# A change to a kernel

A Trainium2 kernel in Tile for eight cores. Each change is traced through the code before it is run; then its result is given, and at the end why.

## The inputs

From the reference program:

~~~python
D_MODEL = 1024
BATCH = 1
SEQ = 256
DEPTH = 2
CHUNK = 64
HEAD_DIM = 64
SSM_WIDTH = D_MODEL // 4
ATT_WIDTH = (D_MODEL - SSM_WIDTH) // 2
RET_WIDTH = D_MODEL - SSM_WIDTH - ATT_WIDTH
ATT_HEADS = ATT_WIDTH // HEAD_DIM
RET_HEADS = RET_WIDTH // HEAD_DIM
IN_COLS = 3 * ATT_WIDTH + 4 * RET_WIDTH + SSM_WIDTH
ATT_LEFT_CHUNKS = 8
ATT_BAND = (ATT_LEFT_CHUNKS + 1) * CHUNK
REL_CLIP = 256
ROPE_BASE = 10000.0
SSM_GROUP = 16
SSM_GROUPS = SSM_WIDTH // SSM_GROUP
SSM_STATE = 64
PEER_HEADS = 8
PEER_TOPK = 16
PEER_NKEYS = 128
PEER_QDIM = 256
PEER_N = PEER_NKEYS * PEER_NKEYS
PEER_BLOCK = 128
EPS = 1e-6
kernel_name = 'hybrid_streaming_encoder_block'
~~~

## The kernel

This version passes the check below. Parts that the changes do not touch are left out, as marked.

~~~python
import math
import numpy as np
import concourse.bass as bass
from concourse import mybir
BF = mybir.dt.bfloat16
F32 = mybir.dt.float32
U32 = mybir.dt.uint32
AL = mybir.AluOpType
AF = mybir.ActivationFunctionType
AX = mybir.AxisListType
GROUP = [list(range(8))]
EPS = 1e-6
HEAD_SLOTS = (0, 2, 3, 4, 6, 7)
CAND = ((0, 0, 1, 16), (16, 1, 3, 8), (40, 4, 4, 3), (52, 8, 8, 1))
MAGIC = float(1.5 * 2 ** 23)
TWO_PI = 6.283185
def input_shard_spec():
    e = ("core_a", "core_b", "hbm")
    return {
        "x": (None, e, None),
        "ssm_lambda_re": (None, e, None),
        "ssm_lambda_im": (None, e, None),
# ... lines 23 to 48 left out
    sel = np.zeros((48, 3, 240), np.float32)
# ... lines 50 to 53 left out
def kernel(tc, ins, outs, dbg=None):
    nc = tc.nc
    V, S, P, T, SP = nc.vector, nc.scalar, nc.gpsimd, nc.tensor, nc.sync
# ... lines 57 to 61 left out
    pid = SP.partition_id()
    hsel = (pid * 3) // 4
    cp = tc.sbuf_pool(name="const", bufs=1)
    wk = tc.sbuf_pool(name="work", bufs=1)
    pp = tc.psum_pool(name="ps", bufs=6)
    pu = tc.psum_pool(name="pu", bufs=2)
    E = mybir.EngineType
    with cp as cp, wk as wk, pp as pp, pu as pu, tc.manual_schedule(engines={E.PE, E.DVE, E.Activation, E.SP}):
        def ps_tile(shape, dt=F32, name="ps"):
            n = int(np.prod(shape[1:]))
            t = pp.tile([128, 2048 // mybir.dt.size(dt)], dt, name=name, tag="ps")
            a = t[0:shape[0], 0:n]
            if len(shape) == 3:
                a = a.rearrange("p (a b) -> p a b", a=shape[1])
            elif len(shape) == 4:
                a = a.rearrange("p (a b c) -> p a b c", a=shape[1], b=shape[2])
            return a
        def exchange(dst, src, mode, pat):
            with tc.collective(replica_groups=GROUP, shared_outs=[dst], sems=1) as cc:
                (r,) = cc.sems
                inc = cc.remote_dma_broadcast_einops(dst, src, remote_sem=r, **{mode: pat})
                cc.wait_inc(r, inc, acquire=[dst])
        idf = cp.tile([128, 128], F32, name="idf")
        idb = cp.tile([128, 128], BF, name="idb")
        P.memset(idf[:], 0.0)
        P.affine_select(out=idf[:], in_=idf[:], compare_op=AL.not_equal, fill=1.0, base=0,
                        pattern=[[-1, 128]], channel_multiplier=1)
        rowc = wk.tile([8, 128], BF, name="rowc", tag="snd")
        S.dma_start(out=rowc[:], in_=ins["c"][0].rearrange("(k p) -> k p", p=128))
        xs = cp.tile([128, 256], F32, name="xs0")
        xb = cp.tile([128, 256], BF, name="xb")
        for q in range(4):
            (S if q % 2 else SP).dma_start(out=xb[32 * q:32 * q + 32, :], in_=ins["x"][0][:, q * 256:(q + 1) * 256])
        rows = wk.tile([44, 128], BF, name="rows", tag="snd2")
        lamr = cp.tile([2, 3, 128], BF, name="lamr")
        ldt2 = cp.tile([2, 2], BF, name="ldt2")
        drow = cp.tile([2, 32], BF, name="drow")
        P.dma_start(out=lamr[:, 0, :], in_=ins["ssm_lambda_re"].rearrange("l g p -> l (g p)"))
        P.dma_start(out=lamr[:, 1, :], in_=ins["ssm_lambda_im"].rearrange("l g p -> l (g p)"))
        P.dma_start(out=ldt2[:], in_=ins["ssm_log_dt"][:, :])
        P.dma_start(out=drow[:], in_=ins["ssm_d"][:, :])
        braw = cp.tile([128, 2, 2, 16], BF, name="braw")
        cn = cp.tile([32, 2, 2, 128], BF, name="cn")
        P.memset(cn[:], 0.0)
        for ri, nm in enumerate(("ssm_b_re", "ssm_b_im")):
            P.dma_start(out=braw[:, :, ri, :], in_=ins[nm].rearrange("l g p c -> (g p) l c"))
        for ri, nm in enumerate(("ssm_c_re", "ssm_c_im")):
            for g in range(2):
                P.dma_start(out=cn[16 * g:16 * g + 16, :, ri, 64 * g:64 * g + 64], in_=ins[nm][:, g].rearrange("l c p -> c l p"))
        def wada_src(l):
            return ins["w_ada"][l].rearrange("(k p) c -> p k c", p=128)
        def load_wada_a(l):
            wa = wk.tile([128, 8, 768], BF, name=f"wa{l}", tag="wa")
            for k in range(0, 8, 4):
                SP.dma_start(out=wa[:, k:k + 4, 0:256], in_=wada_src(l)[:, k:k + 4, 0:2048][:, :, bass.ds(pid * 256, 256)])
            return wa
        def load_wada_b(l, wa, gate=None):
            if gate is not None:
                V.tensor_copy(wa[0:1, 0, 256:257], gate)
            for k in range(0, 8, 2):
                SP.dma_start(out=wa[:, k:k + 2, 256:768], in_=wada_src(l)[:, k:k + 2, 2048:6144][:, :, bass.ds(pid * 512, 512)])
        def load_win(l, gate=None):
            wt = cp.tile([128, 8, 608], BF, name=f"wt{l}", tag="wt", bufs=1)
            if gate is not None:
                V.tensor_copy(wt[0:1, 0, 448:449], gate)
            w = ins["w_in"][l].rearrange("(k p) c -> p k c", p=128)
            def sec(dst, base):
                SP.dma_start(out=wt[:, :, dst:dst + 64], in_=w[:, :, base:base + 384][:, :, bass.ds(hsel * 64, 64)])
            SP.dma_start(out=wt[:, :, 448:480], in_=w[:, :, 2688:2944][:, :, bass.ds(pid * 32, 32)])
            for dst, base in ((128, 1152), (192, 1536), (0, 0), (64, 384), (256, 768), (320, 1920), (384, 2304)):
                sec(dst, base)
            return wt
        def swap_win(wt):
            sv = wt[:, :, 128:256].rearrange("p k (s h j) -> p k s h j", s=2, h=2)
            dv = wt[:, :, 480:608].rearrange("p k (s h j) -> p k s h j", s=2, h=2)
            for h in range(2):
                S.copy(dv[:, :, :, h, :], sv[:, :, :, 1 - h, :])
        rels = {}
        def load_rel(l):
            rr = wk.tile([128, 256], BF, name=f"rr{l}", tag="rr", bufs=1)
            b = ins["rel_bias"][l][bass.ds(hsel, 1), 129:385]
            src = bass.AP(b.tensor, b.offset, [[1, 128], [1, 256]], runtime_checks=b.runtime_checks)
            SP.dma_start(out=rr[:], in_=src)
            rels[l] = rr
        relb = []
        def make_rel(l):
            bt = cp.tile([128, 384], F32, name=f"bt{l}")
            f = rels[l][:]
            st = f.ap[0][0]
            def rev(off, n):
                return bass.AP(f.tensor, f.offset + off, [[st, 128], [-1, n]])
            S.copy(bt[:, 0:128], rev(127, 128))
            S.copy(bt[:, 128:384], rev(255, 256))
            P.memset(bt[0:64, 64:128], -1e30)
            P.memset(bt[0:64, 320:384], -1e30)
            relb.append(bt)
        wa0 = load_wada_a(0)
        for l in range(2):
            SP.dma_start(out=rows[6 * l:6 * l + 2, :],
                         in_=ins["b_ada"][l, 0:2048][bass.ds(pid * 256, 256)].rearrange("(k p) -> k p", p=128))
            SP.dma_start(out=rows[6 * l + 2:6 * l + 6, :],
                         in_=ins["b_ada"][l, 2048:6144][bass.ds(pid * 512, 512)].rearrange("(k p) -> k p", p=128))
        SP.dma_start(out=rows[12:28, :], in_=ins["norm_mix"].rearrange("l (k p) -> (l k) p", p=128))
        SP.dma_start(out=rows[28:44, :], in_=ins["norm_ffn"].rearrange("l (k p) -> (l k) p", p=128))
        wts = [load_win(0)]
        rot = cp.tile([128, 2, 256], F32, name="rot")
        dec = cp.tile([128, 384], F32, name="dec")
        def load_tabs(gate):
            V.tensor_copy(rot[0:1, 0, 0:1], gate)
            SP.dma_start(out=rot[:], in_=rot_d[:, :, :])
            load_rel(0)
            SP.dma_start(out=dec[:], in_=dec_d[:, :, :].rearrange("h p c -> p h c")[:, bass.ds(hsel, 1), :])
            load_small()
            SP.dma_start(out=selr[:], in_=sel_d[:, :, :])
        rowm = cp.tile([16, 128], BF, name="rowm")
        sel = cp.tile([48, 3, 240], BF, name="sel")
        fnb = cp.tile([128, 256], BF, name="fnb")
        def load_small():
            for l in range(2):
                o = 8 * l
                SP.dma_start(out=rowm[o:o + 6, 0:64], in_=ins["merge_gain"][l][0:384].rearrange("(k p) -> k p", p=64))
                SP.dma_start(out=rowm[o:o + 6, 64:128], in_=ins["merge_gain"][l][384:768].rearrange("(k p) -> k p", p=64))
                SP.dma_start(out=rowm[o + 6:o + 8, :], in_=ins["merge_gain"][l][768:1024].rearrange("(k p) -> k p", p=128))
        selr = wk.tile([48, 3, 240], F32, name="selr", tag="z1")
        def load_late():
            for q in range(4):
                SP.dma_start(out=fnb[32 * q:32 * q + 32, :],
                             in_=ins["final_norm"][q * 256:(q + 1) * 256].unsqueeze(0).broadcast_to([32, 256]))
        nhalf = cp.tile([128, 8], F32, name="nhalf")
        P.memset(nhalf[:], -0.5)
        onesb = cp.tile([128, 1], BF, name="onesb")
        P.memset(onesb[:], 1.0)
        trow = cp.tile([128, 256], F32, name="trow")
        P.iota(trow[:], [[1, 256]], base=0, channel_multiplier=0, allow_small_or_imprecise_dtypes=True)
        V.tensor_copy(idb[:], idf[:])
        sblk = cp.tile([128, 128], F32, name="sblk")
        V.tensor_reduce(out=sblk[:, 0:32], in_=idf[:].rearrange("p (q t) -> p t q", q=4), axis=AX.X, op=AL.add)
        V.tensor_scalar(out=sblk[:, 0:32], in0=sblk[:, 0:32], scalar1=1.0 / 1024, scalar2=None, op0=AL.mult)
        for q in range(1, 4):
            V.tensor_copy(sblk[:, 32 * q:32 * q + 32], sblk[:, 0:32])
        def load_wout(l, gate=None):
            wo = cp.tile([128, 8, 1024], BF, name=f"wo{l}", tag="wo", bufs=1)
            w = ins["w_out"][l]
            wr = w[0:768, :].rearrange("(s n p) c -> s p n c", p=64, s=2)
            wg = wk.tile([32, 8, 512], BF, name=f"wg{l}", tag="wg")
            if gate is not None:
                V.tensor_copy(wg[0:1, 0, 0:1], gate)
            SP.dma_start(out=wg[:], in_=ins["w_glu"][l].rearrange("(r p) c -> p r c", p=32))
            for n in range(2):
                SP.dma_start(out=wo[:, 6 + n, :], in_=w[768 + 128 * n:896 + 128 * n, :])
            for s in range(2):
                for n in range(0, 6, 2):
                    SP.dma_start(out=wo[64 * s:64 * s + 64, n:n + 2, :], in_=wr[s, :, n:n + 2, :])
            return wo, wg
        def scale_wout(l, wo):
            for k in range(6, 8):
                V.tensor_scalar(out=wo[:, k, :], in0=wo[:, k, :], scalar1=colm[:, 8 * l + k:8 * l + k + 1],
                                scalar2=None, op0=AL.mult)
        def load_wq(l):
            wq = cp.tile([128, 8, 256], BF, name=f"wq{l}", tag="wqh", bufs=1)
            src = ins["peer_w_q"][l].rearrange("(k p) c -> p k c", p=128)
            for k in range(0, 8, 4):
                SP.dma_start(out=wq[:, k:k + 4, :], in_=src[:, k:k + 4, :])
            sk = wk.tile([128, 2, 128], BF, name="sk", tag="sk")
            SP.dma_start(out=sk[:], in_=ins["peer_subkeys"][l][0].rearrange("s k d -> k s d"))
            return wq, sk
        def prep_sk(l, sk):
            skT = cp.tile([128, 2, 128], BF, name=f"skT{l}", tag="skT", bufs=1)
            pt = pu.tile([128, 8, 128], BF, name="pt", tag="pu")
            for i in range(2):
                T.transpose(pt[:, i, :], sk[:, i, :], idb[:])
            S.copy(skT[:], pt[:, 0:2, :])
            return skT
        def bulk(dst, i, src):
            if i % 3 == 2:
                SP.dma_start(out=dst[0:64, i, :], in_=src[0:64])
                SP.dma_start(out=dst[64:128, i, :], in_=src[64:128])
            else:
                SP.dma_start(out=dst[:, i, :], in_=src)
        class UStream:
            def __init__(self, l, auto):
                self.l, self.q, self.nd, self.nt, self.uT, self.auto, self.land = l, [], 0, 0, None, auto, None
            def dma(self, gate=None):
                if self.auto:
                    self.auto -= 1
                    ur = wk.tile([128, 1024], BF, name="ur", tag="ur", bufs=3)
                    if gate is not None:
                        V.tensor_copy(ur[0:1, 0:1], gate)
                    SP.dma_start(out=ur[:], in_=ins["peer_u"][self.l][self.nd * 128:(self.nd + 1) * 128, :])
                    self.q.append(ur[:])
                    self.nd += 1
            live = False
            def pre(self, gate):
                self.live = True
                for n in range(3):
                    self.dma(gate if n == 0 else None)
            def landing(self, gate, n):
                if self.land is None:
                    self.land = cp.tile([128, 16, 1024], BF, name=f"ul{self.l}", tag="vt", bufs=1)
                if gate is not None:
                    V.tensor_copy(self.land[0:1, self.nd, 0:1], gate)
                for _ in range(n):
                    i = self.nd
                    bulk(self.land, i, ins["peer_u"][self.l][i * 128:(i + 1) * 128, :])
                    self.q.append(self.land[:, i, :])
                    self.nd += 1
            def step(self, engs):
                for e in engs:
                    if self.uT is None:
                        self.uT = cp.tile([128, 16, 8, 128], BF, name=f"uT{self.l}", tag="uT", bufs=1)
                    ur = self.q.pop(0)
                    pt = pu.tile([128, 8, 128], BF, name="pt", tag="pu")
                    for k in range(8):
                        T.transpose(pt[:, k, :], ur[:, k * 128:(k + 1) * 128], idb[:])
                    if e == "v":
                        V.tensor_copy(self.uT[:, self.nt, :, :], pt[:])
                    elif e == "s":
                        S.copy(self.uT[:, self.nt, :, :], pt[:])
                    else:
                        V.tensor_copy(self.uT[:, self.nt, 0:5, :], pt[:, 0:5, :])
                        S.copy(self.uT[:, self.nt, 5:8, :], pt[:, 5:8, :])
                    self.nt += 1
                    if self.live:
                        self.dma()
        def load_v(l, gate):
            vt = cp.tile([128, 16, 1024], BF, name=f"vt{l}", tag="vt", bufs=1)
            V.tensor_copy(vt[0:1, 0, 0:1], gate)
            src = ins["peer_v"][l].rearrange("(i p) c -> p i c", p=128)
            for i in range(16):
                bulk(vt, i, src[:, i, :])
            return vt
        us0 = UStream(0, 4)
        cps = ps_tile([128, 8], BF)
        T.transpose(cps, rowc[:], idb[0:8, 0:8])
        ccol = cp.tile([128, 2, 8], F32, name="ccol")
        V.tensor_copy(ccol[:, 0, :], cps)
        S.activation(ccol[:, 1, :], ccol[:, 0, :], AF.Tanh, scale=0.5)
        V.tensor_scalar(out=ccol[:, 1, :], in0=ccol[:, 1, :], scalar1=0.5, scalar2=0.5, op0=AL.mult, op1=AL.add)
        cond = cp.tile([128, 8], BF, name="cond")
        V.tensor_tensor(out=cond[:], in0=ccol[:, 1, :], in1=ccol[:, 0, :], op=AL.mult)
        V.tensor_copy(xs[:], xb[:])
        cols = cp.tile([128, 44], F32, name="cols")
        def make_cols():
            cp2 = ps_tile([128, 44], BF)
            T.transpose(cp2, rows[:], idb[0:44, 0:44])
            V.tensor_copy(cols[:], cp2)
        wk1 = cp.tile([1, 2], F32, name="wk1")
        def warm_gelu():
            S.activation(wk1[:, 0:1], nhalf[0:1, 0:1], AF.Gelu_apprx_tanh)
        def mod_mm(l, wa, part):
            c0, n = ((0, 2), (2, 4))[part]
            pm = ps_tile([128, n])
            for k in range(8):
                for t in range(n):
                    T.matmul(pm[:, t:t + 1], lhsT=wa[:, k, (c0 + t) * 128:(c0 + t + 1) * 128], rhs=cond[:, k:k + 1],
                             start=(k == 0 and t == 0), stop=(k == 7), skip_group_check=True)
            mc = cp.tile([128, n], F32, name=f"mc{l}{part}")
            V.tensor_tensor(out=mc[:], in0=pm, in1=cols[:, 6 * l + c0:6 * l + c0 + n], op=AL.add)
            ma = cp.tile([128, 8, n], F32, name=f"ma{l}{part}")
            exchange(ma[:], mc[:], "repeat", "R p f -> S p R f")
            return ma[:].rearrange("p r f -> p (r f)")
        def mod_ab1(l, m):
            a = cp.tile([128, 8], F32, name=f"a1{l}")
            V.scalar_tensor_tensor(out=a[:], in0=m[:, 8:16], scalar=1.0, in1=cols[:, 12 + 8 * l:20 + 8 * l],
                                   op0=AL.add, op1=AL.mult)
            return dict(A1=a[:], B1=m[:, 0:8])
        def mod_ab2(l, m):
            a = cp.tile([128, 8], F32, name=f"a2{l}")
            V.scalar_tensor_tensor(out=a[:], in0=m[:, 16:24], scalar=1.0, in1=cols[:, 28 + 8 * l:36 + 8 * l],
                                   op0=AL.add, op1=AL.mult)
            mods[l].update(A2=a[:], B2=m[:, 8:16])
        def mod_g(l, m, gi):
            o = (0, 24)[gi]
            gb = wk.tile([128, 2, 4, 32], F32, name="gb", tag="gb")
            P.tensor_copy(gb[:], m[:, o:o + 8].rearrange("p (q b) -> p b q", b=2).unsqueeze(3).broadcast_to([128, 2, 4, 32]))
            def fin():
                gp = ps_tile([128, 2, 128])
                for b in range(2):
                    T.matmul(gp[:, b, :], lhsT=gb[:, b].rearrange("p q t -> p (q t)"), rhs=idf[:], start=True, stop=True)
                g = cp.tile([128, 256], F32, name=f"g{l}{gi}", tag=f"g{gi}", bufs=1)
                S.copy(g[:], gp.rearrange("p b f -> p (b f)"))
                mods[l][f"G{gi + 1}"] = g
            return fin
        colm = cp.tile([128, 16], F32, name="colm")
        mgain = []
        def merge_cols():
            cpm = ps_tile([128, 16], BF)
            T.transpose(cpm, rowm[:], idb[0:16, 0:16])
            S.copy(colm[:], cpm)
            for l in range(2):
                mgt = cp.tile([128, 8], F32, name=f"mgain{l}")
                P.memset(mgt[:], 0.0)
                for a, b, n in ((0, 0, 1), (2, 1, 3), (6, 4, 2)):
                    P.tensor_copy(mgt[:, a:a + n], colm[:, 8 * l + b:8 * l + b + n])
                mgain.append(mgt)
        def frac(dst, src, tmp, eng):
            eng.tensor_scalar(out=tmp, in0=src, scalar1=MAGIC, scalar2=MAGIC, op0=AL.add, op1=AL.subtract)
            eng.tensor_tensor(out=dst, in0=src, in1=tmp, op=AL.subtract)
        ssmw = {}
        sc = cp.tile([128, 16, 2], F32, name="sc")
        dt_, mag, th, fr, t0, t1, sn, cs, den, nr, fre, fim, nfim, tq = [sc[:, j, :] for j in range(14)]
        dcol = cp.tile([32, 2], F32, name="dcol")
        def ssm_scalars():
            V.tensor_copy(lamr[:, 2, :].rearrange("l (g p) -> l g p", g=2), ldt2[:].unsqueeze(2).broadcast_to([2, 2, 64]))
            lps = ps_tile([128, 4, 2], BF)
            for j in range(3):
                T.transpose(lps[:, j, :], lamr[:, j, :], idb[0:2, 0:2])
            T.transpose(lps[0:32, 3, :], drow[:], idb[0:2, 0:2])
            lam = cp.tile([128, 3, 2], F32, name="lam")
            V.tensor_copy(lam[:], lps[:, 0:3, :])
            V.tensor_copy(dcol[:], lps[0:32, 3, :])
            lr, li = lam[:, 0, :], lam[:, 1, :]
            S.activation(dt_, lam[:, 2, :], AF.Exp)
            V.tensor_tensor(out=t0, in0=lr, in1=dt_, op=AL.mult)
            S.activation(mag, t0, AF.Exp)
            V.tensor_tensor(out=th, in0=li, in1=dt_, op=AL.mult)
            V.tensor_scalar(out=th, in0=th, scalar1=1.0 / (2 * math.pi), scalar2=None, op0=AL.mult)
            frac(fr, th, t1, V)
            yield
            S.activation(sn, fr, AF.Sin, scale=TWO_PI)
            V.tensor_scalar(out=tq, in0=fr, scalar1=0.25, scalar2=None, op0=AL.add)
            frac(cs, tq, t1, V)
            S.activation(cs, cs, AF.Sin, scale=TWO_PI)
            V.tensor_tensor(out=sn, in0=sn, in1=mag, op=AL.mult)
            V.tensor_tensor(out=cs, in0=cs, in1=mag, op=AL.mult)
            V.tensor_scalar(out=nr, in0=cs, scalar1=-1.0, scalar2=None, op0=AL.add)
            V.tensor_tensor(out=den, in0=lr, in1=lr, op=AL.mult)
            V.tensor_tensor(out=t1, in0=li, in1=li, op=AL.mult)
            V.tensor_tensor(out=den, in0=den, in1=t1, op=AL.add)
            V.reciprocal(den, den)
            V.tensor_tensor(out=t0, in0=nr, in1=lr, op=AL.mult)
            V.tensor_tensor(out=t1, in0=sn, in1=li, op=AL.mult)
            V.tensor_tensor(out=t0, in0=t0, in1=t1, op=AL.add)
            V.tensor_tensor(out=fre, in0=t0, in1=den, op=AL.mult)
            V.tensor_tensor(out=t0, in0=sn, in1=lr, op=AL.mult)
            V.tensor_tensor(out=t1, in0=nr, in1=li, op=AL.mult)
            V.tensor_tensor(out=t0, in0=t0, in1=t1, op=AL.subtract)
            V.tensor_tensor(out=fim, in0=t0, in1=den, op=AL.mult)
            V.tensor_scalar(out=nfim, in0=fim, scalar1=-1.0, scalar2=None, op0=AL.mult)
        def gate(dst, src):
            V.tensor_copy(dst, src)
        def ssm_table(l):
            ph = wk.tile([128, 256], F32, name="ph", tag="junk")
            pr = wk.tile([128, 256], F32, name="pr", tag="c1")
            ct = cp.tile([128, 256], F32, name=f"ct{l}")
            ss = cp.tile([128, 2, 256], F32, name=f"ss{l}")
            V.tensor_scalar(out=ph[:], in0=trow[:], scalar1=fr[:, l:l + 1], scalar2=None, op0=AL.mult)
            frac(ph[:], ph[:], pr[:], V)
            V.tensor_scalar(out=ct[:], in0=ph[:], scalar1=0.25, scalar2=None, op0=AL.add)
            frac(ct[:], ct[:], pr[:], V)
            S.activation(ss[:, 0, :], ph[:], AF.Sin, scale=-TWO_PI)
            S.activation(ss[:, 1, :], ph[:], AF.Sin, scale=TWO_PI)
            yield
            S.activation(ct[:], ct[:], AF.Sin, scale=TWO_PI)
            bb = wk.tile([128, 2, 32], BF, name="bb", tag="bb")
            P.memset(bb[:], 0.0)
            bt_ = wk.tile([128, 2, 16], F32, name="bt_", tag="bt_")
            V.tensor_scalar(out=bt_[:, 0, :], in0=braw[:, l, 1, :], scalar1=nfim[:, l:l + 1], scalar2=None, op0=AL.mult)
            V.tensor_scalar(out=bt_[:, 1, :], in0=braw[:, l, 0, :], scalar1=fim[:, l:l + 1], scalar2=None, op0=AL.mult)
            for ri in range(2):
                for g in range(2):
                    s = slice(64 * g, 64 * g + 64)
                    V.scalar_tensor_tensor(out=bb[s, ri, 16 * g:16 * g + 16], in0=braw[s, l, ri, :], scalar=fre[s, l:l + 1],
                                           in1=bt_[s, ri, :], op0=AL.mult, op1=AL.add)
            ssmw[l] = (ct, ss, bb)
        def ssm_mats(l):
            ct, ss, bb = ssmw[l]
            bps = ps_tile([32, 2, 128], BF)
            for ri in range(2):
                T.transpose(bps[:, ri, :], bb[:, ri, :], idb[:])
            bT = cp.tile([32, 2, 128], BF, name=f"bT{l}")
            V.tensor_copy(bT[:], bps)
            cps2 = ps_tile([128, 2, 32], BF)
            for ri in range(2):
                T.transpose(cps2[:, ri, :], cn[:, l, ri, :], idb[0:32, 0:32])
            cT = cp.tile([128, 4, 32], BF, name=f"cT{l}")
            for j, (ri, sg_) in enumerate(((0, 1.0), (0, -1.0), (1, -1.0), (1, 1.0))):
                V.tensor_scalar(out=cT[:, j, :], in0=cps2[:, ri, :], scalar1=sg_, scalar2=None, op0=AL.mult)
            dd = cp.tile([32, 32], BF, name=f"dd{l}")
            V.tensor_scalar(out=dd[:], in0=idf[0:32, 0:32], scalar1=dcol[:, l:l + 1], scalar2=None, op0=AL.mult)
            ssmw[l] = (ct, ss, mag[:, l:l + 1], bT, cT, dd)
        def rstd_of(x):
            junk = wk.tile([128, 256], F32, name="junk", tag="junk")
            ssum = wk.tile([128, 1], F32, name="ssum", tag="ssum", bufs=2)
            S.activation(junk[:], x, AF.Square, accum_out=ssum[:])
            mp = ps_tile([128, 1])
            T.matmul(mp, lhsT=sblk[:], rhs=ssum[:], start=True, stop=True)
            ms = wk.tile([128, 1], F32, name="ms", tag="ms", bufs=2)
            V.tensor_scalar(out=ms[:], in0=mp, scalar1=EPS, scalar2=None, op0=AL.add)
            rs = wk.tile([128, 1], F32, name="rs", tag="rs", bufs=2)
            P.tensor_tensor(out=rs[:], in0=ms[:], in1=nhalf[:, 0:1], op=AL.pow)
            return rs
        def norm_pt(x, hook=lambda: None):
            rs = rstd_of(x[:])
            hook()
            xn = wk.tile([128, 256], BF, name="xn", tag="xn")
            V.tensor_scalar(out=xn[:], in0=x[:], scalar1=rs[:], scalar2=None, op0=AL.mult)
            pt = ps_tile([128, 2, 128], BF)
            for b in range(2):
                T.transpose(pt[:, b, :], xn[:, b * 128:(b + 1) * 128], idb[:])
            return pt
        def norm_ag(pt, A, B):
            ht = wk.tile([128, 4, 2, 32], BF, name="ht", tag="ht")
            tmp = wk.tile([128, 2, 4, 32], F32, name="tmp", tag="tmp")
            def bc(c):
                return c.rearrange("p (q b) -> p b q", b=2).unsqueeze(3).broadcast_to([128, 2, 4, 32])
            V.tensor_tensor(out=tmp[:], in0=pt.rearrange("p b (q t) -> p b q t", q=4), in1=bc(A), op=AL.mult)
            V.tensor_tensor(out=ht[:].rearrange("p q b t -> p b q t"), in0=tmp[:], in1=bc(B), op=AL.add)
            ha = wk.tile([128, 8, 8, 32], BF, name="ha", tag="ha")
            exchange(ha[:].rearrange("p r k t -> p r (k t)"), ht[:].rearrange("p q b t -> p (q b t)"), "repeat", "R p f -> S p R f")
            return ha
        def mixer(l, ha, wt, hk):
            bt, dl = relb[l], dec
            ct, ss, mg, bT, cT, dd = ssmw[l]
            pz = ps_tile([32, 256])
            for k in range(8):
                T.matmul(pz, lhsT=wt[:, k, 448:480], rhs=ha[:, :, k, :], start=(k == 0), stop=(k == 7))
            uT = wk.tile([32, 256], BF, name="uTs", tag="uTs")
# ... lines 480 to 488 left out
            z1 = wk.tile([128, 2, 256], F32, name="z1", tag="z1")
            z2 = wk.tile([128, 2, 256], F32, name="z2", tag="z2")
            zz = wk.tile([128, 2, 256], F32, name="zz", tag="zz")
# ... lines 492 to 498 left out
            qk = wk.tile([64, 512], BF, name="qk", tag="qk")
# ... lines 500 to 508 left out
            t1 = wk.tile([128, 2, 256], F32, name="t1", tag="t1")
            V.tensor_tensor(out=t1[:], in0=pr, in1=rot[:], op=AL.mult)
            def scan(ri):
                V.tensor_tensor_scan(out=zz[:, ri, :], data0=mg.broadcast_to([128, 256]), data1=z1[:, ri, :], initial=0.0,
                                     op0=AL.mult, op1=AL.add)
            scan(0)
            xz = wk.tile([128, 4, 256], BF, name="xz", tag="xz")
# ... lines 516 to 518 left out
            qr = wk.tile([64, 2, 256], BF, name="qr", tag="qr")
# ... lines 520 to 526 left out
            vv = wk.tile([128, 2, 128], BF, name="vv", tag="vv")
            gt = wk.tile([128, 2, 64], F32, name="gt", tag="gt")
# ... lines 529 to 531 left out
            sa = wk.tile([128, 384], F32, name="sa", tag="sa")
            V.scalar_tensor_tensor(out=sa[:], in0=sp, scalar=0.125, in1=bt[:], op0=AL.mult, op1=AL.add)
            mx = wk.tile([128, 6], F32, name="mx", tag="mx")
            pb = wk.tile([128, 384], BF, name="pb", tag="pb")
            AB = ((0, 128), (128, 384))
# ... lines 537 to 545 left out
            snd2 = wk.tile([32, 8, 32], BF, name="snd2", tag="snd2")
            S.activation(snd2[:].rearrange("p s t -> p (s t)"), pys, AF.Gelu_apprx_tanh)
            sT = wk.tile([32, 8, 32], BF, name="sT", tag="sT")
# ... lines 549 to 552 left out
            sd = wk.tile([128, 384], BF, name="sd", tag="sd")
# ... lines 554 to 560 left out
            bs = wk.tile([128, 2, 6], F32, name="bs", tag="bs")
            mv = wk.tile([128, 2, 2], F32, name="mv", tag="mv")
            yr = wk.tile([128, 2, 64], F32, name="yr", tag="yr")
# ... lines 564 to 567 left out
            rv = wk.tile([128, 2], F32, name="rv", tag="rv")
# ... lines 569 to 576 left out
            yb = wk.tile([128, 2, 64], BF, name="yb", tag="yb")
# ... lines 578 to 581 left out
            pT = wk.tile([128, 3, 128], BF, name="pT", tag="pT")
# ... lines 583 to 586 left out
            snd = wk.tile([128, 8, 32], BF, name="snd", tag="snd")
# ... lines 588 to 593 left out
            mT = wk.tile([128, 8, 32], BF, name="mT", tag="mT")
# ... lines 595 to 597 left out
        def merge(l, mT, sT, wo, wg, x, hk):
# ... lines 599 to 602 left out
            sg = wk.tile([128, 2, 32], F32, name="sg", tag="sg")
# ... lines 604 to 606 left out
            so = wk.tile([128, 2, 32], BF, name="so", tag="so")
            V.scalar_tensor_tensor(out=so[:], in0=sg[:], scalar=1.0, in1=pzg[:, 0:2, :], op0=AL.add, op1=AL.mult)
            sq2 = wk.tile([128, 2, 32], BF, name="sq2", tag="sq2")
# ... lines 610 to 616 left out
            rs_ = wk.tile([128, 1], F32, name="rs_", tag="rs_")
# ... lines 618 to 624 left out
            sq = wk.tile([64, 8, 32], BF, name="sq", tag="sq")
            V.tensor_tensor(out=sq[:], in0=mT[0:64], in1=mT[0:64], op=AL.mult)
            mTg = wk.tile([128, 8, 32], BF, name="mTg", tag="mTg")
# ... lines 628 to 633 left out
            rr_ = wk.tile([128, 1], F32, name="rr_", tag="rr_")
            V.tensor_scalar(out=rr_[:], in0=pst[:, 0:1], scalar1=1.0 / 384, scalar2=EPS, op0=AL.mult, op1=AL.add)
            P.tensor_tensor(out=rr_[:], in0=rr_[:], in1=nhalf[:, 0:1], op=AL.pow)
            c2 = wk.tile([128, 256], F32, name="c2", tag="tmp")
# ... lines 638 to 648 left out
            c1 = wk.tile([128, 256], F32, name="c1", tag="c1")
# ... lines 650 to 653 left out
            x2 = cp.tile([128, 256], F32, name=f"xm{l}", tag="x", bufs=2)
            V.tensor_tensor(out=x2[:], in0=c1[:], in1=c2[:], op=AL.add)
            return x2
        def u_gen(l, ha, uT, act):
            for i2 in range(8):
                up = pu.tile([128, 2, 256], F32, name="up", tag="pu")
                for i in range(2):
                    for k in range(8):
                        T.matmul(up[:, i, :], lhsT=uT[:, 2 * i2 + i, k, :], rhs=ha[:, :, k, :], start=(k == 0), stop=(k == 7))
                        if i == 1 and k == 7:
                            S.activation(act[:, 2 * i2:2 * i2 + 2, :], up[:], AF.Gelu_apprx_tanh)
                        yield
        def route(l, ha, wq, skT, us, tail, plan5, plan6, after_pk=lambda t: None):
            act = wk.tile([128, 16, 256], BF, name="act", tag="act")
            gen = u_gen(l, ha, us.uT, act)
            def ug(n):
                for _ in range(n):
                    next(gen, None)
# ... lines 672 to 675 left out
            qT = wk.tile([128, 2, 256], BF, name="qT", tag="qT")
# ... lines 677 to 684 left out
            pk1 = wk.tile([128, 2, 2, 128], F32, name="pk1", tag="z1")
# ... lines 686 to 688 left out
            tv = wk.tile([128, 2, 2, 16], F32, name="tv", tag="tv")
            scr = wk.tile([128, 2, 2, 128], F32, name="scr", tag="zz")
# ... lines 691 to 697 left out
            tiu = wk.tile([128, 64], U32, name="tiu", tag="tiu")
            tif = wk.tile([128, 2, 2, 16], BF, name="tif", tag="tif")
            cd = wk.tile([128, 2, 60], F32, name="cd", tag="cd")
# ... lines 701 to 708 left out
            bv = wk.tile([128, 2, 16], F32, name="bv", tag="bv")
            sc2 = wk.tile([128, 2, 60], F32, name="sc2", tag="sc2")
# ... lines 711 to 716 left out
            gd = wk.tile([128, 2, 16], F32, name="gd", tag="gd")
            ge = wk.tile([128, 2, 16], F32, name="ge", tag="ge")
            V.tensor_tensor(out=gd[:], in0=bv[:], in1=bv[:, :, 0:1].broadcast_to([128, 2, 16]), op=AL.subtract)
            S.activation(ge[:], gd[:], AF.Tanh, scale=0.5)
            ru = wk.tile([128, 2, 32], U32, name="ru", tag="ru")
# ... lines 722 to 724 left out
            rk = wk.tile([128, 2, 32], BF, name="rk", tag="rk")
            V.tensor_copy(rk[:], ru[:])
            pkb = wk.tile([128, 2, 48], BF, name="pkb", tag="pkb")
            eqs = {}
            for s in (1, 0):
                eq = wk.tile([128, 16, 32], BF, name="eq", tag=("xz", "t1")[s])
# ... lines 731 to 734 left out
            g2 = wk.tile([128, 2, 16], F32, name="g2", tag="g2")
            sm = wk.tile([128, 2, 2], F32, name="sm", tag="sm")
            def dec_sum(s):
                with nc.allow_low_precision(reason="one nonzero integer below 128 in each sum"):
                    V.tensor_reduce(out=pkb[:, :, 16 + 16 * s:32 + 16 * s], in_=eqs[s][:].rearrange("p r (b k) -> p b k r", b=2), axis=AX.X, op=AL.add)
# ... lines 740 to 751 left out
            pks = wk.tile([48, 8, 32], BF, name="pks", tag="pks")
            V.tensor_copy(pks[:].rearrange("p s t -> p (s t)"), pkp)
            pkr = wk.tile([48, 8, 32], BF, name="pkr", tag="pkr")
# ... lines 755 to 762 left out
            pkT = wk.tile([128, 3, 32], BF, name="pkT", tag="pkT")
# ... lines 764 to 767 left out
            oab = cp.tile([128, 2, 128, 32], BF, name="oab", tag="wo", bufs=1)
            gs = wk.tile([128, 2, 128, 16], BF, name="gs", tag="gs")
            gr = wk.tile([128, 2, 8, 256], BF, name="gr", tag="wg")
            def bc(ty, w):
                return pkT[:, ty, w].unsqueeze(1).broadcast_to([128, 128, 16])
# ... lines 773 to 792 left out
        def combine(l, act, gr, vt, x, pre):
# ... lines 794 to 798 left out
            vs = wk.tile([128, 8, 256], BF, name="vs", tag="wg")
# ... lines 800 to 808 left out
            vr = wk.tile([128, 8, 256], BF, name="vr", tag="ha")
            exchange(vr[:], vs[:], "rearrange", "R p S f -> S p R f")
            return vr
        def residual(l, vr, x):
            pz = ps_tile([128, 256])
            for r in range(8):
                T.matmul(pz, lhsT=idb[:], rhs=vr[:, r, :], start=(r == 0), stop=(r == 7))
            t = wk.tile([128, 256], F32, name="vt_", tag="c1")
            V.tensor_tensor(out=t[:], in0=pz, in1=mods[l]["G2"][:], op=AL.mult)
            x2 = cp.tile([128, 256], F32, name=f"xe{l}", tag="x", bufs=2)
            V.tensor_tensor(out=x2[:], in0=t[:], in1=x[:], op=AL.add)
            return x2
        mods = {}
        scal = ssm_scalars()
        next(scal)
        pt = norm_pt(xs)
        make_cols()
        maa = mod_mm(0, wa0, 0)
        next(scal, None)
        load_tabs(maa[0:1, 0:1])
        mods[0] = mod_ab1(0, maa)
        ha = norm_ag(pt, mods[0]["A1"], mods[0]["B1"])
        load_wada_b(0, wa0, ha[0:1, 0, 0, 0:1])
        tab = ssm_table(0)
        next(tab)
        next(tab, None)
        ssm_mats(0)
        swap_win(wts[0])
        make_rel(0)
        merge_cols()
        warm_gelu()
        iota_k = cp.tile([128, 2, 128], U32, name="iota_k")
        P.iota(iota_k[:], [[0, 2], [1, 128]], base=0, channel_multiplier=0)
        code = cp.tile([128, 2, 60], U32, name="code")
        for o, a0, na, nb_ in CAND:
            P.iota(code[:, :, o:o + na * nb_], [[0, 2], [16, na], [1, nb_]], base=16 * a0, channel_multiplier=0)
        io16 = cp.tile([128, 16, 32], BF, name="io16")
        P.iota(io16[:], [[1, 16], [0, 32]], base=0, channel_multiplier=0, allow_small_or_imprecise_dtypes=True)
        iob = cp.tile([128, 128, 16], BF, name="iob")
        P.iota(iob[:], [[1, 128], [0, 16]], base=0, channel_multiplier=0, allow_small_or_imprecise_dtypes=True)
        P.tensor_copy(sel[:], selr[:])
        x = xs
        st = {}
        us0.landing(ha[0:1, 0, 0, 0:1], 8)
        st["wo"] = load_wout(0)
        def hooks(us, plan, extra):
            def f(n):
                us.step(plan.get(n, ""))
                if n in extra:
                    extra[n]()
            return f
        def mod0b():
            mab = mod_mm(0, wa0, 1)
            mod_ab2(0, mab)
            st["g"] = mod_g(0, mab, 0)
            st["mab"] = mab
        def after0():
            st["g"]()
            scale_wout(0, st["wo"][0])
            st["g"] = mod_g(0, st["mab"], 1)
        def late_g(l):
            st["g"]()
        def got_mT0():
            us0.landing(st["mT"][0:1, 0, 0:1], 1)
            st["wq"] = load_wq(0)
            us0.landing(None, 3)
            us0.pre(None)
            us0.live = False
        hk = hooks(us0, {1: "s", 3: "vsv", 4: "s", 5: "ss"}, {1: mod0b, 3: after0, 9: got_mT0})
        st["mT"], sT = mixer(0, ha, wts[0], hk)
        x = merge(0, st["mT"], sT, *st["wo"], x, hk)
        dbg("xm0", x[:])
        pt = norm_pt(x, lambda: us0.step("s"))
        ha = norm_ag(pt, mods[0]["A2"], mods[0]["B2"])
        st["skT"] = prep_sk(0, st["wq"][1])
        us0.step("vsvs")
        st["g"]()
        us0.live = True
        vt = load_v(0, ha[0:1, 0, 0, 0:1])
        load_late()
        us1 = UStream(1, 7)
        def after_pk0(pkT):
            us1.pre(pkT[0:1, 0, 0:1])
        def tail0():
            us1.step("vsvs")
            wts.append(load_win(1, st["gr"][0:1, 1, 0, 0:1]))
            st["wa"] = load_wada_a(1)
            load_wada_b(1, st["wa"])
            load_rel(1)
        gr, act = route(0, ha, st["wq"][0], st["skT"], us0, tail0, "sss", "s", after_pk0)
        def pre0():
            tab = ssm_table(1)
            next(tab)
            next(tab, None)
            swap_win(wts[1])
            make_rel(1)
            warm_gelu()
        vr = combine(0, act, gr, vt, x, pre0)
        maa = mod_mm(1, st["wa"], 0)
# ... lines 908 to 912 left out
        pt = norm_pt(x, lambda: us1.step("s"))
        mods[1] = mod_ab1(1, maa)
        ha = norm_ag(pt, mods[1]["A1"], mods[1]["B1"])
# ... lines 916 to 922 left out
        def after1():
            st["g"]()
            scale_wout(1, st["wo"][0])
            st["g"] = mod_g(1, mab, 1)
            st["skT"] = prep_sk(1, st["wq"][1])
# ... lines 928 to 930 left out
        pt = norm_pt(x, lambda: us1.step("s"))
        ha = norm_ag(pt, mods[1]["A2"], mods[1]["B2"])
# ... lines 933 to 938 left out
        rs = rstd_of(x[:])
        fo = wk.tile([128, 256], BF, name="fo", tag="xn")
        V.scalar_tensor_tensor(out=fo[:], in0=x[:], scalar=rs[:], in1=fnb[:], op0=AL.mult, op1=AL.mult)
        fa = wk.tile([128, 8, 256], BF, name="fa", tag="ha")
# ... lines 943 to 946 left out
~~~

## The check

Each version is built for the chip and then run in the instruction-level simulator with its race detector on. The run must end, and the outputs must be finite and agree with the reference within bounds. A version can fail by a data race, a semaphore race, a deadlock, NaN or inf, wrong values, a read of memory that it has not written, or a refusal by the build. The simulator fills memory that was never written with NaN and refuses most reads of bytes that still belong to an earlier tile. Tile gives a tile its slot at its first write; tiles of one tag take their slots in the order in which the code first writes them, while other ready work may be reordered; a deadlock over slots is found when the kernel is built.

## Change 1, to the kernel above

~~~diff
--- before.py
+++ after.py
@@ -92,22 +92,33 @@
         xb = cp.tile([128, 256], BF, name="xb")
         for q in range(4):
             (S if q % 2 else SP).dma_start(out=xb[32 * q:32 * q + 32, :], in_=ins["x"][0][:, q * 256:(q + 1) * 256])
-        rows = wk.tile([44, 128], BF, name="rows", tag="snd2")
+        rows = wk.tile([38, 128], BF, name="rows", tag="snd2")
+        S.dma_start(out=rows[6:22, :], in_=ins["norm_mix"].rearrange("l (k p) -> (l k) p", p=128))
+        S.dma_start(out=rows[22:38, :], in_=ins["norm_ffn"].rearrange("l (k p) -> (l k) p", p=128))
+        rowsb = wk.tile([6, 128], BF, name="rowsb", tag="qT")
         lamr = cp.tile([2, 3, 128], BF, name="lamr")
         ldt2 = cp.tile([2, 2], BF, name="ldt2")
         drow = cp.tile([2, 32], BF, name="drow")
+        P.dma_start(out=ldt2[:], in_=ins["ssm_log_dt"][:, :])
         P.dma_start(out=lamr[:, 0, :], in_=ins["ssm_lambda_re"].rearrange("l g p -> l (g p)"))
         P.dma_start(out=lamr[:, 1, :], in_=ins["ssm_lambda_im"].rearrange("l g p -> l (g p)"))
-        P.dma_start(out=ldt2[:], in_=ins["ssm_log_dt"][:, :])
         P.dma_start(out=drow[:], in_=ins["ssm_d"][:, :])
         braw = cp.tile([128, 2, 2, 16], BF, name="braw")
         cn = cp.tile([32, 2, 2, 128], BF, name="cn")
+        nhalf = cp.tile([128, 8], F32, name="nhalf")
+        P.memset(nhalf[:], -0.5)
+        onesb = cp.tile([128, 1], BF, name="onesb")
+        P.memset(onesb[:], 1.0)
+        trow = cp.tile([128, 256], F32, name="trow")
+        P.iota(trow[:], [[1, 256]], base=0, channel_multiplier=0, allow_small_or_imprecise_dtypes=True)
         P.memset(cn[:], 0.0)
-        for ri, nm in enumerate(("ssm_b_re", "ssm_b_im")):
-            P.dma_start(out=braw[:, :, ri, :], in_=ins[nm].rearrange("l g p c -> (g p) l c"))
-        for ri, nm in enumerate(("ssm_c_re", "ssm_c_im")):
-            for g in range(2):
-                P.dma_start(out=cn[16 * g:16 * g + 16, :, ri, 64 * g:64 * g + 64], in_=ins[nm][:, g].rearrange("l c p -> c l p"))
+        def load_bc():
+            for ri, nm in enumerate(("ssm_b_re", "ssm_b_im")):
+                SP.dma_start(out=braw[:, :, ri, :], in_=ins[nm].rearrange("l g p c -> (g p) l c"))
+            for ri, nm in enumerate(("ssm_c_re", "ssm_c_im")):
+                for g in range(2):
+                    SP.dma_start(out=cn[16 * g:16 * g + 16, :, ri, 64 * g:64 * g + 64],
+                                 in_=ins[nm][:, g].rearrange("l c p -> c l p"))
         def wada_src(l):
             return ins["w_ada"][l].rearrange("(k p) c -> p k c", p=128)
         def load_wada_a(l):
@@ -156,22 +167,17 @@
             P.memset(bt[0:64, 320:384], -1e30)
             relb.append(bt)
         wa0 = load_wada_a(0)
-        for l in range(2):
-            SP.dma_start(out=rows[6 * l:6 * l + 2, :],
-                         in_=ins["b_ada"][l, 0:2048][bass.ds(pid * 256, 256)].rearrange("(k p) -> k p", p=128))
-            SP.dma_start(out=rows[6 * l + 2:6 * l + 6, :],
-                         in_=ins["b_ada"][l, 2048:6144][bass.ds(pid * 512, 512)].rearrange("(k p) -> k p", p=128))
-        SP.dma_start(out=rows[12:28, :], in_=ins["norm_mix"].rearrange("l (k p) -> (l k) p", p=128))
-        SP.dma_start(out=rows[28:44, :], in_=ins["norm_ffn"].rearrange("l (k p) -> (l k) p", p=128))
+        def load_bada(l, dst):
+            SP.dma_start(out=dst[0:2, :], in_=ins["b_ada"][l, 0:2048][bass.ds(pid * 256, 256)].rearrange("(k p) -> k p", p=128))
+            SP.dma_start(out=dst[2:6, :], in_=ins["b_ada"][l, 2048:6144][bass.ds(pid * 512, 512)].rearrange("(k p) -> k p", p=128))
+        load_bada(0, rows)
         wts = [load_win(0)]
         rot = cp.tile([128, 2, 256], F32, name="rot")
         dec = cp.tile([128, 384], F32, name="dec")
         def load_tabs(gate):
             V.tensor_copy(rot[0:1, 0, 0:1], gate)
             SP.dma_start(out=rot[:], in_=rot_d[:, :, :])
-            load_rel(0)
             SP.dma_start(out=dec[:], in_=dec_d[:, :, :].rearrange("h p c -> p h c")[:, bass.ds(hsel, 1), :])
-            load_small()
             SP.dma_start(out=selr[:], in_=sel_d[:, :, :])
         rowm = cp.tile([16, 128], BF, name="rowm")
         sel = cp.tile([48, 3, 240], BF, name="sel")
@@ -182,17 +188,15 @@
                 SP.dma_start(out=rowm[o:o + 6, 0:64], in_=ins["merge_gain"][l][0:384].rearrange("(k p) -> k p", p=64))
                 SP.dma_start(out=rowm[o:o + 6, 64:128], in_=ins["merge_gain"][l][384:768].rearrange("(k p) -> k p", p=64))
                 SP.dma_start(out=rowm[o + 6:o + 8, :], in_=ins["merge_gain"][l][768:1024].rearrange("(k p) -> k p", p=128))
-        selr = wk.tile([48, 3, 240], F32, name="selr", tag="z1")
+        selr = wk.tile([48, 3, 240], F32, name="selr", tag="gs")
+        load_rel(0)
+        load_bc()
+        load_small()
+        load_bada(1, rowsb)
         def load_late():
             for q in range(4):
                 SP.dma_start(out=fnb[32 * q:32 * q + 32, :],
                              in_=ins["final_norm"][q * 256:(q + 1) * 256].unsqueeze(0).broadcast_to([32, 256]))
-        nhalf = cp.tile([128, 8], F32, name="nhalf")
-        P.memset(nhalf[:], -0.5)
-        onesb = cp.tile([128, 1], BF, name="onesb")
-        P.memset(onesb[:], 1.0)
-        trow = cp.tile([128, 256], F32, name="trow")
-        P.iota(trow[:], [[1, 256]], base=0, channel_multiplier=0, allow_small_or_imprecise_dtypes=True)
         V.tensor_copy(idb[:], idf[:])
         sblk = cp.tile([128, 128], F32, name="sblk")
         V.tensor_reduce(out=sblk[:, 0:32], in_=idf[:].rearrange("p (q t) -> p t q", q=4), axis=AX.X, op=AL.add)
@@ -300,11 +304,16 @@
         cond = cp.tile([128, 8], BF, name="cond")
         V.tensor_tensor(out=cond[:], in0=ccol[:, 1, :], in1=ccol[:, 0, :], op=AL.mult)
         V.tensor_copy(xs[:], xb[:])
-        cols = cp.tile([128, 44], F32, name="cols")
+        cols = cp.tile([128, 38], F32, name="cols")
+        colb = cp.tile([128, 6], F32, name="colb")
         def make_cols():
-            cp2 = ps_tile([128, 44], BF)
-            T.transpose(cp2, rows[:], idb[0:44, 0:44])
+            cp2 = ps_tile([128, 38], BF)
+            T.transpose(cp2, rows[:], idb[0:38, 0:38])
             V.tensor_copy(cols[:], cp2)
+        def make_colb():
+            cp2 = ps_tile([128, 6], BF)
+            T.transpose(cp2, rowsb[:], idb[0:6, 0:6])
+            V.tensor_copy(colb[:], cp2)
         wk1 = cp.tile([1, 2], F32, name="wk1")
         def warm_gelu():
             S.activation(wk1[:, 0:1], nhalf[0:1, 0:1], AF.Gelu_apprx_tanh)
@@ -316,18 +325,18 @@
                     T.matmul(pm[:, t:t + 1], lhsT=wa[:, k, (c0 + t) * 128:(c0 + t + 1) * 128], rhs=cond[:, k:k + 1],
                              start=(k == 0 and t == 0), stop=(k == 7), skip_group_check=True)
             mc = cp.tile([128, n], F32, name=f"mc{l}{part}")
-            V.tensor_tensor(out=mc[:], in0=pm, in1=cols[:, 6 * l + c0:6 * l + c0 + n], op=AL.add)
+            V.tensor_tensor(out=mc[:], in0=pm, in1=(cols, colb)[l][:, c0:c0 + n], op=AL.add)
             ma = cp.tile([128, 8, n], F32, name=f"ma{l}{part}")
             exchange(ma[:], mc[:], "repeat", "R p f -> S p R f")
             return ma[:].rearrange("p r f -> p (r f)")
         def mod_ab1(l, m):
             a = cp.tile([128, 8], F32, name=f"a1{l}")
-            V.scalar_tensor_tensor(out=a[:], in0=m[:, 8:16], scalar=1.0, in1=cols[:, 12 + 8 * l:20 + 8 * l],
+            V.scalar_tensor_tensor(out=a[:], in0=m[:, 8:16], scalar=1.0, in1=cols[:, 6 + 8 * l:14 + 8 * l],
                                    op0=AL.add, op1=AL.mult)
             return dict(A1=a[:], B1=m[:, 0:8])
         def mod_ab2(l, m):
             a = cp.tile([128, 8], F32, name=f"a2{l}")
-            V.scalar_tensor_tensor(out=a[:], in0=m[:, 16:24], scalar=1.0, in1=cols[:, 28 + 8 * l:36 + 8 * l],
+            V.scalar_tensor_tensor(out=a[:], in0=m[:, 16:24], scalar=1.0, in1=cols[:, 22 + 8 * l:30 + 8 * l],
                                    op0=AL.add, op1=AL.mult)
             mods[l].update(A2=a[:], B2=m[:, 8:16])
         def mod_g(l, m, gi):
@@ -371,6 +380,7 @@
             V.tensor_copy(lam[:], lps[:, 0:3, :])
             V.tensor_copy(dcol[:], lps[0:32, 3, :])
             lr, li = lam[:, 0, :], lam[:, 1, :]
+            yield
             S.activation(dt_, lam[:, 2, :], AF.Exp)
             V.tensor_tensor(out=t0, in0=lr, in1=dt_, op=AL.mult)
             S.activation(mag, t0, AF.Exp)
@@ -389,6 +399,7 @@
             V.tensor_tensor(out=t1, in0=li, in1=li, op=AL.mult)
             V.tensor_tensor(out=den, in0=den, in1=t1, op=AL.add)
             V.reciprocal(den, den)
+            yield
             V.tensor_tensor(out=t0, in0=nr, in1=lr, op=AL.mult)
             V.tensor_tensor(out=t1, in0=sn, in1=li, op=AL.mult)
             V.tensor_tensor(out=t0, in0=t0, in1=t1, op=AL.add)
@@ -411,8 +422,8 @@
             frac(ct[:], ct[:], pr[:], V)
             S.activation(ss[:, 0, :], ph[:], AF.Sin, scale=-TWO_PI)
             S.activation(ss[:, 1, :], ph[:], AF.Sin, scale=TWO_PI)
+            S.activation(ct[:], ct[:], AF.Sin, scale=TWO_PI)
             yield
-            S.activation(ct[:], ct[:], AF.Sin, scale=TWO_PI)
             bb = wk.tile([128, 2, 32], BF, name="bb", tag="bb")
             P.memset(bb[:], 0.0)
             bt_ = wk.tile([128, 2, 16], F32, name="bt_", tag="bt_")
@@ -454,6 +465,8 @@
         def norm_pt(x, hook=lambda: None):
             rs = rstd_of(x[:])
             hook()
+            return norm_fin(x, rs)
+        def norm_fin(x, rs):
             xn = wk.tile([128, 256], BF, name="xn", tag="xn")
             V.tensor_scalar(out=xn[:], in0=x[:], scalar1=rs[:], scalar2=None, op0=AL.mult)
             pt = ps_tile([128, 2, 128], BF)
@@ -820,33 +833,39 @@
             return x2
         mods = {}
         scal = ssm_scalars()
+        pt = norm_pt(xs, lambda: next(scal))
         next(scal)
-        pt = norm_pt(xs)
         make_cols()
         maa = mod_mm(0, wa0, 0)
-        next(scal, None)
-        load_tabs(maa[0:1, 0:1])
-        mods[0] = mod_ab1(0, maa)
-        ha = norm_ag(pt, mods[0]["A1"], mods[0]["B1"])
-        load_wada_b(0, wa0, ha[0:1, 0, 0, 0:1])
         tab = ssm_table(0)
         next(tab)
-        next(tab, None)
-        ssm_mats(0)
-        swap_win(wts[0])
-        make_rel(0)
-        merge_cols()
-        warm_gelu()
+        next(scal)
         iota_k = cp.tile([128, 2, 128], U32, name="iota_k")
         P.iota(iota_k[:], [[0, 2], [1, 128]], base=0, channel_multiplier=0)
         code = cp.tile([128, 2, 60], U32, name="code")
         for o, a0, na, nb_ in CAND:
             P.iota(code[:, :, o:o + na * nb_], [[0, 2], [16, na], [1, nb_]], base=16 * a0, channel_multiplier=0)
+        mods[0] = mod_ab1(0, maa)
+        ha = norm_ag(pt, mods[0]["A1"], mods[0]["B1"])
+        next(scal, None)
+        next(tab, None)
+        swap_win(wts[0])
+        ssm_mats(0)
+        make_rel(0)
+        merge_cols()
+        make_colb()
+        warm_gelu()
+        load_tabs(ha[0:1, 0, 0, 0:1])
+        load_wada_b(0, wa0)
         io16 = cp.tile([128, 16, 32], BF, name="io16")
-        P.iota(io16[:], [[1, 16], [0, 32]], base=0, channel_multiplier=0, allow_small_or_imprecise_dtypes=True)
         iob = cp.tile([128, 128, 16], BF, name="iob")
-        P.iota(iob[:], [[1, 128], [0, 16]], base=0, channel_multiplier=0, allow_small_or_imprecise_dtypes=True)
-        P.tensor_copy(sel[:], selr[:])
+        def late_consts(gate):
+            V.tensor_copy(io16[0:1, 0, 0:1], gate)
+            V.tensor_copy(iob[0:1, 0, 0:1], gate)
+            V.tensor_copy(sel[0:1, 0, 0:1], gate)
+            P.iota(io16[:], [[1, 16], [0, 32]], base=0, channel_multiplier=0, allow_small_or_imprecise_dtypes=True)
+            P.iota(iob[:], [[1, 128], [0, 16]], base=0, channel_multiplier=0, allow_small_or_imprecise_dtypes=True)
+            P.tensor_copy(sel[:], selr[:])
         x = xs
         st = {}
         us0.landing(ha[0:1, 0, 0, 0:1], 8)
@@ -883,6 +902,7 @@
         st["skT"] = prep_sk(0, st["wq"][1])
         us0.step("vsvs")
         st["g"]()
+        late_consts(ha[0:1, 0, 0, 0:1])
         us0.live = True
         vt = load_v(0, ha[0:1, 0, 0, 0:1])
         load_late()
~~~

### Trace

1. Hunks in order.
- Hunk 1: `rows` shrinks from 44 to 38 rows, and its norm loads move to the Activation queue. New `rowsb` [6,128] takes tag "qT". `ldt2` loads first. `nhalf`, `onesb` and `trow` move up. The `braw`/`cn` loads become `load_bc` on SP.
- Hunk 2: `load_bada(l, dst)` replaces the b_ada loop. `load_rel(0)` and `load_small()` leave `load_tabs`.
- Hunk 3: `selr` moves from tag "z1" to "gs". `load_rel(0)`, `load_bc()`, `load_small()` and `load_bada(1, rowsb)` run ungated.
- Hunks 4 and 5: `cols` has 38 columns and `colb` has 6; the offsets in `mod_mm`, `mod_ab1` and `mod_ab2` change.
- Hunks 6 to 8: two more yields in `ssm_scalars`; the Sin on `ct` moves above the yield in `ssm_table`.
- Hunk 9: `norm_pt` is split, with `norm_fin` as its tail.
- Hunks 10 and 11: the start sequence is reordered; `load_wada_b` loses its gate; `late_consts` builds `io16`, `iob` and `sel` after the second `norm_ag`.

2. Does the row map match the column reads? `rows[0:6]` holds layer 0's b_ada (2 + 4 rows), `rows[6:22]` holds norm_mix (2 × 8), and `rows[22:38]` holds norm_ffn (2 × 8). `mod_mm(0, ., 0)` reads `cols[:, 0:2]`, and part 1 reads 2:6. `mod_ab1` reads `6 + 8 * l:14 + 8 * l`: 6:14 for layer 0 and 14:22 for layer 1. `mod_ab2` reads 22:30 and 30:38. All are consistent. For l = 1, `(cols, colb)[l][:, c0:c0 + n]` reads `colb` 0:2 and 2:6, which `load_bada(1, rowsb)` fills in the same order. All 38 rows and all 6 rows are written before the transposes, so no unwritten byte enters.

3. Are the new transposes legal? `T.transpose(cp2, rowsb[:], idb[0:6, 0:6])` takes [6,128] bf16 to [128,6] bf16 in PSUM. The Trainium skill says transposes write the input dtype in pairs of 2-byte slots; counts of 38 and 6 are even with unit step, so every element lands at its own address. VectorE then reads PSUM and writes SBUF, which is allowed.

4. Generator order. The yields in `ssm_scalars` are Y1 (after `lr, li`), Y2 (after `frac(fr, th, t1, V)`) and Y3 (after `V.reciprocal(den, den)`).
- The hook in `norm_pt(xs, lambda: next(scal))` runs to Y1. `lam` and `dcol` are written.
- `next(scal)` runs to Y2. `dt_`, `mag`, `th` and `fr` are written.
- `next(tab)` reads `fr` and `trow`, both written, and leaves `ct` and `ss` complete.
- `next(scal)` runs to Y3. `sn`, `cs`, `nr` and `den` are written.
- `next(scal, None)` finishes with `fre`, `fim` and `nfim`.
- `next(tab, None)` then reads those three and `braw`.

Could scratch `t1` be live across Y3? After Y3 `t0` and `t1` are rewritten before they are read. For layer 1, `pre0` calls `next(tab)` and `next(tab, None)`, so the same two segments run. Every value exists before it is read.

5. Does `ct` survive the moved Sin? VectorE `frac(ct[:], ct[:], pr[:], V)` precedes `S.activation(ct[:], ct[:], AF.Sin, scale=TWO_PI)` in code, and the tracked dependency orders them. Values are the same as before.

6. Tag "qT": `rowsb` is written by `load_bada(1, rowsb)` and last read in `make_colb()`. The next tile of the tag is `qT` in `route`, much later. It is [128,2,256] bf16, 1024 bytes, against 256 for `rowsb`. The slot is free when it is needed. Tag "snd2" likewise passes from `rows` after `make_cols()` to the mixer's tile.

7. Tag "gs": `selr` takes 3·240·4 = 2880 bytes, inside the 2·128·16·2 = 8192 of `gs`. Its only reader is now `P.tensor_copy(sel[:], selr[:])` in `late_consts`, called before `route`. Could `gs` wait on a reader that waits on `gs`? That copy needs the `selr` DMA and the VectorE write `V.tensor_copy(sel[0:1, 0, 0:1], gate)`, and that write needs the second `ha`. None of these needs `route`. No cycle. The "z1" slot falls to 2048 bytes, which covers `z1` and `pk1`.

8. Are `io16`, `iob` or `sel` read before `late_consts`? The printed lines give no earlier read. The 48-row `pks`/`pkr` and the [128,16,32] `eq` tiles in `route` match their shapes. Mixer and merge are partly left out and nothing is guessed there. In `late_consts` the one-element gate writes come first and the Pool writes cover each whole tile, so no gate value is left. Tile orders the overlapping writes across VectorE and Pool.

9. SP queue, in manual order: x, `wa0` part a, b_ada 0, `load_win(0)`, `load_rel(0)`, `load_bc`, `load_small`, b_ada 1, then `load_tabs`. Does an early item wait on a late one? `load_bc` waits for `P.memset(cn[:], 0.0)`, which waits for nothing on SP. `load_tabs(ha[0:1, 0, 0, 0:1])` waits on the first exchanges. Those need `wa0` part a, `rows` and x, all ahead on the queue, with the norm rows on the Activation queue. No circle is found.

10. `load_wada_b(0, wa0)` without its gate: it writes columns 256:768, while `mod_mm(0, wa0, 0)` reads 0:256. The regions are disjoint, and part 1 is read later in `mod0b` under a tracked dependency. The removed wait was a pacing device; the SP queue still stands behind the gated `rot` load.

11. PSUM slots with bufs=6: the order is cps, mp, lps, pt, cp2, pm, bps, cps2, cpm, and colb's cp2. `pt` is fourth, and the tenth tile is the one from `make_colb()`. `norm_ag` reads `pt` on VectorE earlier in code than that transpose, so VectorE reaches the read without needing the tenth tile. The lps transposes sit between mp and pt on TensorE. They wait on the `lamr` copy, which VectorE reaches after `ms`, and `ms` needs only mp. No slot deadlock.

12. Engine rules for the moved DMAs. The Trainium skill says a casting DMA must be issued from GpSimd, and `load_bc` now goes through SP. If the ssm_b or ssm_c inputs were float32 the build would object. Other inputs (x, c, norm_mix, b_ada, merge_gain) go into bf16 tiles from SP or ACT in the passing code, which points to bf16 inputs throughout, though no printed line gives the ssm dtypes. The destinations step partitions in dim 0 only, and `load_rel(0)` keeps its form.

13. Names: `load_bc`, `load_rel`, `load_small` and `load_bada` are all defined above their calls. `selr` is created before `load_tabs` runs. `nhalf` is written before `rstd_of` and `warm_gelu`. `rot[0:1, 0, 0:1]` takes a bf16 gate into float32, a cast VectorE performs.

14. Weighing. No fault follows from the printed lines. The riskiest new access is `selr` on "gs", held until `late_consts`; the call `late_consts(ha[0:1, 0, 0, 0:1])` ahead of `route(0, ...)` closes it. The residual risks are the ssm dtype under SP and an unseen early read of `sel`, `io16` or `iob`. The forecast is a pass.

Verdict before the run: it passes the check (chance of passing: 85 in 100).

### Result

The version passed the check.

## Why change 1 passed

A near version deadlocked:

~~~text
concourse.bass_interp.DeadlockException: Deadlock detected!
Tile z1_424 (needed by I-428, InstTensorTensor from kernel.py::507) is waiting for a slot of tag 'z1' (without tag= or offset=, a tile's tag is its name) of pool 'work' (bufs=1); all of that tag's slots are held by selr_163.
If the tiles on a line above must be live at the same time, raise bufs= for their tag or give some of them another tag.
Core 0, ins I-429, InstTensorTensor from kernel.py::508 deadlocked waiting for instruction I-428, InstTensorTensor from kernel.py::507 to complete in instruction I-429
[cut]
~~~

From that version to this one:

~~~diff
--- before.py
+++ after.py
@@ -189,5 +189,5 @@
                 SP.dma_start(out=rowm[o:o + 6, 64:128], in_=ins["merge_gain"][l][384:768].rearrange("(k p) -> k p", p=64))
                 SP.dma_start(out=rowm[o + 6:o + 8, :], in_=ins["merge_gain"][l][768:1024].rearrange("(k p) -> k p", p=128))
-        selr = wk.tile([48, 3, 240], F32, name="selr", tag="z1")
+        selr = wk.tile([48, 3, 240], F32, name="selr", tag="gs")
         load_rel(0)
         load_bc()
~~~

The tightest place is the life of `selr`. Its last read, `P.tensor_copy(sel[:], selr[:])`, moved from before `mixer` into `late_consts`, called after the second `norm_ag` of layer 0. There the write `V.tensor_copy(sel[0:1, 0, 0:1], gate)`, whose gate is that later `ha`, precedes the copy. So `selr` keeps its slot until `mixer`, `merge` and that exchange are done.

Rule, from the message and the code: tiles of one tag share its slots, here `bufs=1`, and a new tile waits until the holder is released after its last access.

With `tag="z1"` the next tile is `z1` in `mixer`. It waits for `selr`, `selr` for the copy, the copy for the gate, and the gate for `mixer`: a circle. The message names the first link: `z1_424` waits and all slots of its tag are held by `selr_163`. The other links are read from the code. Tile found it while building, so nothing reached a chip.

With `tag="gs"` the next tile is `gs` in `route`, called after `late_consts(ha[0:1, 0, 0, 0:1])`. Nothing that the copy waits for needs `route`, so the slot comes free, and `selr` needs 2880 bytes per partition against 8192 for `gs`.

The earlier kernel also used "z1" for `selr`; it was safe because the copy ran before `mixer`, without that gate.

The trace in hindsight. The forecast was right. Step 7 decided it: it asked whether "gs" could wait on a reader that waits on it, and closed that by finding that nothing the copy needs depends on `route`. Its 2880, 8192 and 2048 bytes recount correctly, as do step 6's 256 and 1024 and step 11's ten PSUM tiles.

Step 9 is false in "wa0 part a, rows and x, all ahead on the queue": two of the four x pieces go through `S`, as does `c`. Its conclusion stands.

Steps 8 and 12 rested on left-out reads and on unprinted ssm dtypes; the pass settles both doubts for this version in the checker.

To carry over. When a tile's last read moves later, behind a gate, list every tile of its tag in a pool with bufs=1 and check that none is first written by work the gate depends on.
